# A change to a kernel

A Trainium2 kernel in raw Bass. Each change is traced through the code before it is run; then its result is given, and at the end why.

## The inputs

From the reference program:

~~~python
D_MODEL = 1024
BATCH = 1
SEQ = 512
DEPTH = 1
DEC_BATCH = 8
DEC_SEQ = 4
PAST_LEN = 1024
PAGE_SIZE = 128
EPS = 1e-6
SSD_HEAD_DIM = 64
SSD_INNER = D_MODEL
SSD_HEADS = SSD_INNER // SSD_HEAD_DIM
SSD_GROUPS = 4
SSD_HPG = SSD_HEADS // SSD_GROUPS
SSD_STATE = 128
SSD_CONV = 4
SSD_CHUNK = 128
SSD_CONV_DIM = SSD_INNER + 2 * SSD_GROUPS * SSD_STATE
ATT_HEADS = 8
ATT_HEAD_DIM = 128
ATT_KV_HEADS = 2
ATT_GROUP = ATT_HEADS // ATT_KV_HEADS
IDX_HEADS = 8
IDX_DIM = 64
TOPK_MAX = 256
Q_BLOCK = 128
N_BUCKETS = 32
MAX_DISTANCE = 128
SC_WIDTH = D_MODEL
SC_KERNEL = 3
N_EXPERT_GROUPS = 4
EXPERTS_PER_GROUP = 8
N_EXPERTS = N_EXPERT_GROUPS * EXPERTS_PER_GROUP
EXPERT_FF = 256
TOP_K_EXPERTS = 2
N_IN = sum(IN_SIZES)
kernel_name = "hybrid_ssd_dsa_shortconv_hmoe_step"
F32 = jnp.float32
~~~

The reference program's inputs, by name, type and shape:

~~~text
x_prompt: float32 [1, 512, 1024]
x_sample: float32 [8, 4, 1024]
c_prompt: float32 [1, 1024]
c_sample: float32 [8, 1024]
cache_k: float32 [1, 80, 128, 2, 128]
cache_v: float32 [1, 80, 128, 2, 128]
cache_kidx: float32 [1, 80, 128, 64]
state_ssm: float32 [1, 8, 16, 64, 128]
state_ssm_conv: float32 [1, 8, 3, 2048]
state_sc_conv: float32 [1, 8, 2, 1024]
page_table: int32 [8, 8]
ada_w: float32 [1, 1024, 6144]
ada_b: float32 [1, 6144]
norm1_w: float32 [1, 1024]
norm2_w: float32 [1, 1024]
w_in: float32 [1, 1024, 11352]
ssm_conv_w: float32 [1, 4, 2048]
ssm_conv_b: float32 [1, 2048]
ssm_dt_bias: float32 [1, 16]
ssm_a_log: float32 [1, 16]
ssm_d: float32 [1, 16]
ssm_norm_w: float32 [1, 1024]
sc_conv_w: float32 [1, 3, 1024]
rel_bias: float32 [32, 8]
w_out_ssm: float32 [1, 1024, 1024]
w_out_att: float32 [1, 1024, 1024]
w_out_sc: float32 [1, 1024, 1024]
w_o: float32 [1, 1024, 1024]
router_group_w: float32 [1, 1024, 4]
router_expert_w: float32 [1, 1024, 32]
exp_w_gate: float32 [1, 32, 1024, 256]
exp_w_up: float32 [1, 32, 1024, 256]
exp_w_down: float32 [1, 32, 256, 1024]
final_norm_w: float32 [1024]
~~~

## The kernel

This version passes the check below. Parts that the changes do not touch are left out, as marked.

~~~python
from contextlib import ExitStack
import numpy as np
import concourse.bass as bass
from concourse import mybir
F32 = mybir.dt.float32
I32 = mybir.dt.int32
U32 = mybir.dt.uint32
ACT = mybir.ActivationFunctionType
ALU = mybir.AluOpType
AX = mybir.AxisListType.X
P = 128
D = 1024
DC = D // P
SEQ = 512
QT = SEQ // P
NB, NS = 8, 4
NEW = NB * NS
NT = SEQ + NEW
HALF = NT // 2
NSEQ = 1 + NB
# ... lines 21 to 29 left out
H_SSD, P_SSD, N_SSD, G_SSD = 16, 64, 128, 4
# ... lines 31 to 37 left out
NE, FF = 32, 256
NG, EPG = 4, 8
NP = NE // 2
CAP = 64
# ... lines 42 to 71 left out
def shape_constants():
# ... lines 73 to 77 left out
    def put(name, a):
        full = np.zeros((P,) + a.shape[1:], np.float32)
# ... lines 80 to 105 left out
CONST_AT = {}
_at = 0
for _name, _a in shape_constants().items():
    CONST_AT[_name] = (_at, _a.shape[1])
    _at += _a.shape[1]
CONST_W = _at
# ... lines 112 to 119 left out
PARAM_W = _at
class Link:
    def __init__(self, eng, sem):
        self.eng, self.sem, self.n = eng, sem, 0
    def __call__(self, ins):
        ins.then_inc(self.sem, 1)
        self.n += 1
        self.eng.wait_ge(self.sem, self.n)
# ... lines 128 to 130 left out
    def at(self, start, *dims, parts=P, base=0):
        n = int(np.prod(dims))
        assert start + n <= self.size, (start, dims, self.size)
        v = self.t[base:base + parts, start:start + n]
        if len(dims) == 2:
            v = v.rearrange("p (a b) -> p a b", b=dims[1])
        if len(dims) == 3:
            v = v.rearrange("p (a b c) -> p a b c", b=dims[1], c=dims[2])
        return v
def build(nc, ins, outs):
    ctx = ExitStack()
    with ctx:
        in_use = []
        def sem(name):
            in_use.append(nc.alloc_semaphore(name=name))
            return in_use[-1]
# ... lines 147 to 151 left out
        A = Arena(ctx.enter_context(nc.sbuf_tensor("arena", [P, size], F32)), size)
# ... lines 153 to 156 left out
        a_const, a_param = take(CONST_W), take(PARAM_W)
        def const(name, parts=P):
            at, w = CONST_AT[name]
            return A.at(a_const + at, w, parts=parts)
# ... lines 161 to 163 left out
        mods = A.at(take(48 * NSEQ), 48, NSEQ)
        gain = A.at(take(2 * DC * NSEQ), 2, DC, NSEQ)
        c_silu = A.at(take(DC * 32), DC, 32)
        eps_col = A.at(take(2), 2)
# ... lines 168 to 173 left out
        xT = A.at(a_x, DC, NT)
        a_q = take(15 * NT)
# ... lines 176 to 191 left out
        psum = ctx.enter_context(nc.psum_tensor("psum", [P, 8, 512], F32))
        pair = [psum[:, 2 * i:2 * i + 2, 0:HALF] for i in range(4)]
        QUARTERS = tuple((NEW * j, NEW) for j in range(4))
        QUARTER = NT // 4
        def quarters(ap):
            return ap.rearrange("p (q n) -> p q n", q=4)
        def square_sum(pe, sq, c, bank):
            for q in range(4):
                mm = pe.matmul(psum[32 * q:32 * q + 32, bank, 0:QUARTER], lhsT=const("ones")[:, 0:32],
                               rhs=sq[:, c, q * QUARTER:(q + 1) * QUARTER], start=(c == 0), stop=(c == DC - 1))
            return mm
# ... lines 203 to 294 left out
        with nc.Block() as block:
            @block.sync
            def _(sp):
                sp.dma_start(A.at(a_param, PARAM_W), ins["params"]).then_inc(s_par, 16)
                for n in range(3):
                    load_tile(sp, n)
                sp.dma_start(A.at(a_const, CONST_W), ins["consts"]).then_inc(s_in, 16)
                sp.dma_start(xT, ins["x"]).then_inc(s_x, 16)
                for n in range(3, RING):
                    load_tile(sp, n)
                load_tiles(sp, RING, T_KI + RING)
            @block.scalar
            def _(act):
# ... lines 308 to 322 left out
                for c in range(DC):
                    act.wait_ge(s_xn, c + 1)
                    act.activation(hT[:, c, 0:SEQ], sqT[:, c, 0:SEQ], ACT.Identity,
                                   bias=mods[:, c, 0:1], scale=gain[:, 0, c, 0:1]).then_inc(s_h, 1)
# ... lines 327 to 373 left out
            def _(sp):
                sp.dma_start(page_tab[:], ins["page_table"]).then_inc(s_pt, 16)
                load_tiles(sp, T_KI + RING, T_Q)
                sp.wait_ge(s_ev2, 1)
                write(sp, outs["ki"], kiT[0:D_IDX, :])
                load_tiles(sp, T_Q, T_Z + RING)
                sp.wait_ge(s_ev2, 7)
                write(sp, outs["k"], kT)
                sp.wait_ge(s_ev2, 10)
                write(sp, outs["v"][:, 0:4, :], v_tok[:, 0:4, :])
                write(sp, outs["v"][0:NEW, 4, :], v_tok[0:NEW, 4, :])
            @block.gpsimd
            def _(pool):
                pool.wait_ge(s_pt, 16)
                for a in range(2):
                  with pool.Fori(0, NB // 2) as b:
                    of_seq = [pool.value_load(page_tab[0:1, bass.ds(b * PAGES + (a * (NB // 2) * PAGES + j), 1)],
                                              min_val=0, max_val=POOL - 1) for j in range(PAGES)]
                    for j in range(PAGES):
                        pool.dma_start(
                            kidx[64 * a:64 * a + 64, bass.ds(b, 1), j * PAGE:(j + 1) * PAGE].rearrange(
                                "p a n -> p (a n)"),
                            ins["pages_i"][bass.ds(of_seq[j], 1)].rearrange("a p n -> (a p) n"),
                        ).then_inc(s_kidx, 16)
            @block.tensor
            def _(pe):
# ... lines 400 to 438 left out
                for u in range(3):
                    _, bank = free_pair()
# ... lines 441 to 514 left out
            def _(dve):
# ... lines 516 to 519 left out
                for odd in range(2):
                    src = qiT[64 * odd:64 * odd + 64, :, SEQ:NT].rearrange("p j (b t) -> p b j t", t=NS)
# ... lines 522 to 531 left out
                for k, (qt, h) in enumerate(IDX_UNITS):
                    w = (qt + 1) * P
                    dve.wait_ge(s_relu, k + 1)
                    wcol = small[:, qt, 16 + h:17 + h]
# ... lines 536 to 544 left out
                        link(dve.tensor_tensor(dg, dg, const("future"), ALU.add))
# ... lines 546 to 576 left out
            def _(sp):
                load_tiles(sp, T_Z + RING, T_Z + RING + 48)
                sp.wait_ge(s_state, XBC)
                sp.dma_start(outs["conv"], conv_state).then_inc(s_convout, 16)
                load_tiles(sp, T_Z + RING + 48, T_SHORT + RING)
                sp.wait_ge(s_cgst, 8)
                write(sp, outs["sc_conv"], sc_state)
# ... lines 584 to 601 left out
            def _(pe):
# ... lines 603 to 644 left out
                def new_logits(kc):
# ... lines 646 to 652 left out
                    for b4 in range(4 if kc < 2 else 1):
                        for a in range(2):
                            lo, bank = 64 * a, 4 + 2 * (kc > 0) + a
# ... lines 656 to 697 left out
            def _(act):
                rest = SEQ - HALF
                def tile_out(u):
                    src = pair[u % 2]
# ... lines 702 to 757 left out
            def _(dve):
# ... lines 759 to 838 left out
                for u in range(N_MAIN + 2):
# ... lines 840 to 846 left out
                    if 3 <= u < 6:
# ... lines 848 to 850 left out
                        src = psum[0:NEW, 4 + kc % 2, 0:w]
# ... lines 852 to 898 left out
        def pages_in(eng, k):
            for u in range(0, 16, 4):
                src = ins["pages_k" if u % 8 < 4 else "pages_v"]
# ... lines 902 to 911 left out
            def _(sp):
                sp.wait_ge(s_convout, 16)
                for g in range(4):
                    sp.dma_start(snear[32 * g:32 * g + 32, :], slid(0, NS, 0, P + NS)).then_inc(s_nearl, 16)
                pages_in(sp, 0)
                sp.wait_ge(s_out, outs_written[0])
            @block.gpsimd
            def _(pool):
                pool.memset(qz, 0.0).then_inc(s_qz0, 1)
                pages_in(pool, 1)
# ... lines 922 to 1154 left out
        with nc.Block() as block:
            @block.gpsimd
            def _(pool):
                for m in range(XBC):
                    last = pool.tensor_copy(xn[:, m, :].rearrange("p (b t) -> p b t", t=NS),
                                            seq_new(xb[:, m, :], SEG_P, SEG_S, 0, NS))
                last.then_inc(s_xn, 1)
                pool.tensor_copy(shift_new.rearrange("p c (b t) -> p c b t", t=NS),
                                 mods[:, 24:32, 1:NSEQ].unsqueeze(3).to_broadcast([P, DC, NB, NS])).then_inc(s_shn, 1)
            @block.sync
            def _(sp):
                sp.dma_start(states, ins["state"].rearrange("n (b d) -> n b d", b=NB)).then_inc(s_st6, 16)
                load_tiles(sp, T_MERGE + RING, T_MERGE + 2 * RING)
                sp.wait_ge(s_post, NCU)
                write(sp, outs["ssm_p"], stT)
# ... lines 1170 to 1391 left out
            def _(pool):
                pool.wait_ge(s_csb, NCU)
                pool.wait_ge(s_xn, 1)
                pool.memset(cm7, 0.0).then_inc(s_cm0, 1)
                pool.wait_ge(s_cs7, 1)
                pool.wait_ge(s_dec, 1)
                for a, gp in ROUNDS7:
                    for j in (2, 3):
                        st = part_of(a, gp, j).rearrange("p (h n) -> p h n", n=P_SSD)
                        pool.tensor_tensor(st, st, decays_of(a, gp, j), ALU.mult).then_inc(s_stdec, 1)
# ... lines 1402 to 1472 left out
            def _(dve):
# ... lines 1474 to 1483 left out
                bc = lambda a: a[:, 4, :].unsqueeze(2).to_broadcast([P, H_SSD, P_SSD])
# ... lines 1485 to 1516 left out
            def _(sp):
                for b in range(NB):
                    sp.wait_ge(s_sud, 8 * (b // 4) + 4 + b % 4 + 1)
                    write(sp, outs["ssm_s"][:, b * D:(b + 1) * D], states[:, b, :])
            @block.sync
            def _(sp):
                sp.wait_ge(s_gy, 8)
                sp.dma_start(merged, short_dram.rearrange("m p n -> p m n")).then_inc(s_shin, 16)
                sp.wait_ge(s_out, outs_written[0])
                load_tiles(sp, T_MERGE + 2 * RING, T_END)
            @block.scalar
            def _(act):
# ... lines 1529 to 1535 left out
                for m in range(8):
                    act.wait_ge(s_gy, m + 1)
                    act.activation(sq8[:, m, :], zT[:, m, :], ACT.Square).then_inc(s_sq8, 1)
                for m in range(EARLY):
                    act.activation(early[:, 2 * m + 1, :], early[:, 2 * m + 1, :], ACT.Sigmoid).then_inc(s_eg, 1)
                for e in range(2):
                    sigmoid(e)
                    for g in (2 * e, 2 * e + 1):
# ... lines 1544 to 1546 left out
                        act.activation(halves(rs8[:, g % 2, :]), pair[2 + g % 2], ACT.Sqrt,
                                       bias=eps_col[:, 0:1], scale=1.0 / 256).then_inc(s_std8, 1)
# ... lines 1549 to 1579 left out
            def _(dve):
                link = Link(dve, v_link8)
                for m in range(8):
# ... lines 1583 to 1585 left out
                    dve.sem_inc(s_gy, 1)
# ... lines 1587 to 1595 left out
                for e in range(N_UNITS):
# ... lines 1597 to 1604 left out
                    if e < 2:
                        for g in (2 * e, 2 * e + 1):
                            rs = rs8[:, g % 2, :]
                            dve.wait_ge(s_std8, g + 1)
                            link(dve.reciprocal(rs, rs))
                            for m in (2 * g, 2 * g + 1):
                                dve.scalar_tensor_tensor(zT[:, m, :], zT[:, m, :],
                                                         param("ssm_norm")[:, m:m + 1], rs,
# ... lines 1613 to 1633 stand in the diff
        a_w = a_xb + DC * NT + 2 * D
        W_GU = 2 * DC * FF
        w_gu = [(A.at(a_q, W_GU), A.at(a_q + W_GU, W_GU)), (A.at(a_ring, W_GU), A.at(a_ring + W_GU, W_GU)),
                (A.at(a_h, W_GU), A.at(a_w - 192 - W_GU, W_GU))]
        w_dn = [A.at(a_w, 2, 2 * D), A.at(a_w + 4 * D, 2, 2 * D)]
        a_e = a_q + 8192
        xg = A.at(a_e, 2, D)
        xgT = A.at(a_e + 2048, 2, DC * P)
        yst = A.at(a_e + 4096, 2, D)
        actb = A.at(a_e + 6144, 2, FF)
        actT = A.at(a_e + 6656, 2, 2 * P)
        sil = A.at(a_e + 7168, 2, FF)
        tab_i = A.at(a_e + 7680, NP).bitcast(I32)
        gat_i = A.at(a_e + 7680 + NP, NP).bitcast(I32)
        assert a_e + 7680 + 2 * NP <= a_w - 192 - W_GU
        (s_sq11, s_ss11, s_std11, s_xs, s_xs7, s_xn, s_acc, s_hs11, s_rt, s_rl, s_ge, s_gi, s_pe2,
# ... lines 1650 to 1658 stand in the diff
        s_h2w = [sem(f"h2_written{i}") for i in range(4)]
        acc11 = A.at(a_e + 2048, NT)
        sq11 = A.at(a_e + 2048 + NT, 4, NT)
        a_r11 = a_w + 8 * D
        std11 = A.at(a_r11, P)
        std_new = A.at(a_r11 + P, NEW)
        lgT = A.at(a_r11 + 160, 256)
        lgT_new = A.at(a_r11 + 416, NEW, parts=36)
        rcol = A.at(a_r11 + 448, 5)
        dshift = A.at(a_r11 + 456, DC, NB)
        a_r = a_r11 + NT
        NR = 5
        W_LG = NE + 8
        lg = A.at(a_r, NR, W_LG)
        g8, e8 = A.at(a_r + 220, NR, 8), A.at(a_r + 260, NR, 8)
# ... lines 1674 to 1681 stand in the diff
        both = A.at(a_r + 1040, NR, NE)
        tmp32 = A.at(a_r + 1200, 2, NR, NE)
        rank = A.at(a_r + 1520, 2 * NR)
        p2 = A.at(a_r + 1530, NR)
        mx = A.at(a_r + 1567, 16)
        tabf = A.at(a_r + 1583, NP)
        pick = A.at(a_r + 1600, 2, 2 * NR, NE)
        slot_of = A.at(a_r + 2240, 2 * NR, CAP)
        xn11 = A.at(a_r + 2240, DC, NEW)
        pre = A.at(a_r + 2240 + 2 * NR * CAP, NR, NE)
        wtab = A.at(a_r + 2400 + 2 * NR * CAP, NP)
# ... lines 1693 to 1709 stand in the diff
                        pe.wait_ge(s_res, u - 3)
                    project(pe, T_O + u, pair[u % 4], merged).then_inc(w_used, 1)
            @block.vector
            def _(dve):
                link = Link(dve, v_link10)
                tmp = A.at(a_r + 2420 + 2 * NR * CAP, NEW)
                dve.wait_ge(s_x10, 16)
                rest = SEQ - HALF
                for m in range(8):
# ... lines 1719 to 1725 left out
                    dve.sem_inc(s_res, 1)
# ... lines 1727 to 1733 left out
            def _(act):
                act.activation(std11[:, 0:1], eps_col[:, 0:1], ACT.Sqrt)
                for c in range(DC):
# ... lines 1737 to 1739 left out
                    act.activation(sq11[:, c % 4, :], xT[:, c, :], ACT.Square).then_inc(s_sq11, 1)
# ... lines 1741 to 1744 left out
                for out, src in ((std11, psum[:, 1, 0:P]), (std_new, psum[:, 2, 0:NEW])):
                    act.activation(out, src, ACT.Sqrt, bias=eps_col[:, 0:1], scale=1.0 / D).then_inc(s_std11, 1)
                act.wait_ge(s_rl0, 1)
                act.activation(lgT[0:36, :], psum[0:36, 0, 0:256], ACT.Copy).then_inc(s_lgt, 1)
                def rows_out(i):
                    m = P if i < 4 else NEW
                    act.wait_ge(s_row_ps, i + 1)
# ... lines 1752 to 1755 left out
                    src = psum[0:m, b:b + 2, :]
                    out = row.rearrange("p (a n) -> p a n", n=512)
                    if i < 4:
                        act.activation(out, src, ACT.Identity, scale=rcol[:, i:i + 1]).then_inc(s_row_sb, 1)
                    else:
                        act.activation(out, src, ACT.Copy).then_inc(s_row_sb, 1)
                    act.wait_ge(s_row_sb, i + 1)
                    act.dma_start(h2_rows[i * P:i * P + m, :], row).then_inc(s_h2w[i % 4], 16)
# ... lines 1764 to 1767 left out
                act.activation(gexp, gexp, ACT.Exp).then_inc(s_ge, 1)
                act.wait_ge(s_pe2o, 1)
                act.activation(p2, p2, ACT.Exp).then_inc(s_pe2, 1)
            @block.tensor
            def _(pe):
# ... lines 1773 to 1800 left out
                pe.transpose(psum[0:NEW, 2, 2 * P:2 * P + NEW], std_new[0:NEW, :],
                             const("ident")[0:NEW, 0:NEW]).then_inc(s_rstd11, 1)
                pe.wait_ge(s_lgt, 3)
                for i in range(NR):
                    lo = 64 * (i // 2) if i < 4 else 0
                    src = lgT[lo:lo + 36, i % 2 * P:i % 2 * P + P] if i < 4 else lgT_new
                    at = (i % 2 if i < 4 else 2) * 36
                    pe.transpose(psum[0:src.shape[1], 7 if lo else 6, at:at + 36], src,
                                 const("ident")[lo:lo + 36, lo:lo + 36]).then_inc(s_rt, 1)
                def turn_rows(i):
                    m = P if i < 4 else NEW
                    if i >= 2:
                        pe.wait_ge(s_row_sb, i - 1)
# ... lines 1814 to 1830 left out
                pe.matmul(psum[:, 3, at:at + NE], lhsT=const("upto")[0:NEW, :],
                          rhs=both[0:NEW, 4, :], start=False, stop=True).then_inc(s_rank, 1)
                pe.matmul(psum[:, 2, 0:NE], lhsT=const("ones"), rhs=pre[:, 4, :], start=True, stop=False)
                pe.matmul(psum[:, 2, 0:NE], lhsT=const("ones")[0:NEW, :], rhs=both[0:NEW, 4, :],
                          start=False, stop=True).then_inc(s_rank, 1)
            @block.vector
            def _(dve):
# ... lines 1838 to 1848 left out
                dve.sem_inc(s_rcol, 1)
                dve.reciprocal(std_new, std_new).then_inc(s_rnew, 1)
# ... lines 1851 to 1864 left out
                bc = lambda a, *s: a.to_broadcast([P, *s])
                iota = const("iota")
# ... lines 1867 to 1880 left out
                dve.sem_inc(s_rl, 1)
# ... lines 1882 to 1889 left out
                dve.wait_ge(s_rank, 1)
# ... lines 1891 to 1896 left out
            def _(pool):
                pool.tensor_tensor(dshift, mods[:, 24:32, 1:NSEQ], mods[:, 24:32, 0:1].to_broadcast([P, DC, NB]),
                                   ALU.subtract).then_inc(p_link11, 1)
                pool.memset(xg, 0.0).then_inc(s_rows, 1)
# ... lines 1901 to 1912 left out
                by_token = new.rearrange("p c (b t) -> p c b t", t=NS)
                pool.tensor_tensor(by_token, by_token, dshift.unsqueeze(3).to_broadcast([P, DC, NB, NS]),
                                   ALU.add).then_inc(s_hs11, 1)
            def rounds(eng):
                eng.wait_ge(s_slot, 1)
                return eng.value_load(rounds_i[0:1, 0:1], min_val=1, max_val=ROUNDS)
            @block.sync
            def _(sp):
                def gate_up_in(r, p):
                    sp.wait_ge(s_gu, r * NP + (p if p >= GU else (2, 1, 1)[p]))
                    for e in range(2):
                        sp.dma_start(w_gu[p % GU][e], ins["w_gu"][2 * p + e]).then_inc(wgu_full[p % GU], 16)
                def down_in(r, p):
                    sp.wait_ge(s_dn, r * NP + (p + 1))
                    for e in range(2):
                        sp.dma_start(w_dn[p % 2][:, e, :], ins["w_down"][2 * p + e]).then_inc(wdn_full[p % 2], 16)
                trips = sp.to_reg(1)
                with sp.Fori(0, trips) as r:
# ... lines 1931 to 1935 left out
                    sp.wait_ge(s_slot, 1)
                    sp.reg_load(trips, rounds_i[0:1, 0:1])
                    sp.wait_ge(gath[0], r * (8 * NP) + 16)
                    for p in range(2, NP):
# ... lines 1940 to 1978 stand in the diff
                        mm = pe.transpose(psum[:, c // 4, (c % 4) * P:(c % 4) * P + P],
                                          xg[:, p % 2, c * P:c * P + P], const("ident"))
                    mm.then_inc(s_xps, 1)
                def gate_up(r, p):
                    k = p % 2
                    pe.wait_ge(s_xsb, r * NP + (p + 2))
# ... lines 1985 to 1990 stand in the diff
                            mm = pe.matmul(psum[CAP * e:CAP * e + CAP, 2 + k, :].rearrange("p (o f) -> p o f", o=2),
                                           lhsT=xgT[:, k, at:at + CAP], rhs=wv[:, c],
                                           start=(c == 0), stop=(c == DC - 1))
# ... lines 1994 to 2001 stand in the diff
                    k = p % 2
                    pe.wait_ge(s_asb, r * NP + (p + 1))
                    pe.wait_ge(wdn_full[k], r * (16 * NP) + (p // 2 * 32 + 32))
                    pe.wait_ge(s_yo, r * NP + (p + 1))
                    for h in range(2):
                        for f in range(2):
                            for e in range(2):
                                at = f * P + CAP * e
                                mm = pe.matmul(psum[CAP * e:CAP * e + CAP, 4 + h, :], lhsT=actT[:, k, at:at + CAP],
                                               rhs=w_dn[k][:, e, f * D + h * 512:f * D + h * 512 + 512],
                                               start=(f == 0), stop=(f == 1))
                    mm.then_inc(s_dn, 1)
                def slots(n, o):
# ... lines 2015 to 2021 stand in the diff
                            m = P if i < 4 else NEW
                            for e in range(2):
                                of_e = pick[0:m, o, NR * k + i].rearrange("p (a b) -> p a b", b=2)[:, :, e]
                                mm = pe.matmul(psum[CAP * e:CAP * e + CAP, 7, o * NP:o * NP + NP],
# ... lines 2026 to 2034 stand in the diff
                        if p + 1 < NP:
                            turn_x(r, p + 1)
# ... lines 2037 to 2045 stand in the diff
                    act.wait_ge(s_dn, r * NP + (p + 1))
                    for e in range(2):
                        act.dma_start(w_dn[p % 2][:, e, :], ins["w_down"][2 * p + e]).then_inc(wdn_full[p % 2], 16)
                with act.Fori(0, rounds(act)) as r:
                    for p in range(NP):
                        k = p % 2
                        act.wait_ge(s_gu, r * NP + (p + 3))
                        act.activation(sil[:, k, :], psum[:, 2 + k, 0:FF], ACT.Silu).then_inc(s_silu12, 1)
# ... lines 2054 to 2060 stand in the diff
                    k = p % 2
                    dve.wait_ge(s_silu12, r * NP + (p + 1))
                    dve.tensor_tensor(actb[:, k, :], sil[:, k, :], psum[:, 2 + k, FF:2 * FF],
                                      ALU.mult).then_inc(s_act, 1)
# ... lines 2065 to 2074 stand in the diff
                                      ALU.is_equal).then_inc(s_onehot, 1)
                def x_out(r, p):
                    dve.wait_ge(s_xps, r * NP + (p + 3))
                    dve.tensor_tensor(xgT[:, p % 2, :].rearrange("p (c n) -> p c n", n=P),
                                      psum[:, 0:2, :].rearrange("p a (c n) -> p (a c) n", n=P),
                                      mods[:, 24:32, 0:1].to_broadcast([P, DC, P]), ALU.add).then_inc(s_xsb, 1)
                def places(n):
                    dve.wait_ge(s_tabps, n)
                    dve.tensor_scalar(tabf, psum[:, 7, 0:NP], float(NO_ROW), None, ALU.add).then_inc(s_tabf, 1)
                    dve.wait_ge(s_tabf, n)
# ... lines 2085 to 2090 stand in the diff
                    dve.wait_ge(s_wtab, n)
                link = Link(dve, v_link12)
                bc = lambda a, *s: a.to_broadcast([P, *s])
                dve.wait_ge(s_hs11, 2)
                one_hot_slots()
                dve.wait_ge(s_rank, 2)
                link(dve.tensor_reduce(mx[:, 0:1], psum[:, 2, 0:NE], AX, ALU.max))
                link(dve.scalar_tensor_tensor(mx[:, 1:ROUNDS], const("iota")[:, 1:ROUNDS], float(CAP),
                                              bc(mx[:, 0:1], ROUNDS - 1), ALU.mult, ALU.is_lt))
                link(dve.tensor_reduce(mx[:, 0:1], mx[:, 1:ROUNDS], AX, ALU.add))
                link(dve.tensor_scalar(mx[:, 0:1], mx[:, 0:1], 1.0, None, ALU.add))
                dve.tensor_copy(rounds_i, mx[:, 0:1]).then_inc(s_slot, 1)
# ... lines 2103 to 2229 stand in the diff
                for c in range(DC):
                    dve.scalar_tensor_tensor(quarters(sq13[:, c, :]), quarters(xT[:, c, :]),
                                             param("final")[:, c:c + 1], psum[:, 2:6, 0:QUARTER],
                                             ALU.mult, ALU.mult).then_inc(s_y13, 1)
def inputs_of(x_prompt, x_sample, c_prompt, c_sample, cache_k, cache_v, cache_kidx, state_ssm, state_ssm_conv,
# ... lines 2235 to 2261 left out
    weights = np.concatenate(stream, 0)
# ... lines 2263 to 2287 left out
    pages_i = ci.transpose(0, 2, 1)
    state = f(state_ssm)[0].transpose(3, 0, 1, 2).reshape(N_SSD, NB * D)
    w_gu = np.stack([f(exp_w_gate)[0], f(exp_w_up)[0]], 1)
    w_gu = w_gu.reshape(NE, 2, DC, P, FF).transpose(0, 3, 1, 2, 4).reshape(NE, P, 2 * DC * FF)
# ... lines 2292 to 2297 stand in the diff
        "conv": (P, XBC, 27), "sc_conv": (P, 8, 18), "ssm_s": (N_SSD, NB * D)}
def launch(nc, arrays):
    ins = {k: nc.dram_tensor(f"in_{k}", a.shape, mybir.dt.from_np(a.dtype), kind="ExternalInput").ap()
           for k, a in arrays.items()}
    outs = {k: nc.dram_tensor(f"out_{k}", s, F32, kind="ExternalOutput").ap() for k, s in OUTS.items()}
    build(nc, ins, outs)
# ... lines 2304 to 2326 left out
~~~

## The check

Each version is built for the chip and then run in the instruction-level simulator with its race detector on. The run must end, and the outputs must be finite and agree with the reference within bounds. A version can fail by a data race, a semaphore race, a deadlock, NaN or inf, wrong values, a read of memory that it has not written, or a refusal by the build. The simulator fills memory that was never written with NaN and refuses most reads of bytes that still belong to an earlier tile.

## Change 1, to the kernel above

~~~diff
--- before.py
+++ after.py
@@ -1613,21 +1613,23 @@
                                                          ALU.mult, ALU.mult).then_inc(s_ya, 1)
         s_x10, s_res = sem("x_again"), sem("residual_done")
         v_link10 = sem("dve_link10")
-        s_scattered = sem("all_rows_scattered")
         def by_seq(a):
             return a.rearrange("p (b t) -> p b t", t=NS)
         def per_seq(cols):
             return cols[:, 1:NSEQ].unsqueeze(2).to_broadcast([P, NB, NS])
-        (s_onehot, s_idx, s_gath, s_scat, s_rows, s_wgu, s_wdn, s_xps, s_xsb, s_gu, s_act, s_silu12, s_aps,
+        (s_onehot, s_idx, s_gath, s_oh, s_rows, s_wgu, s_wdn, s_xps, s_xsb, s_gu, s_act, s_silu12, s_aps,
          s_asb) = (sem(n) for n in (
-            "slot_onehot", "gather_index", "rows_gathered", "rows_scattered", "rows_cleared", "wgu_loaded",
+            "slot_onehot", "gather_index", "rows_gathered", "slot_tokens_ready", "rows_cleared", "wgu_loaded",
             "wdown_loaded", "x_turned", "x_out", "gate_up", "act_ready", "silu_ready", "act_turned", "act_out"))
         s_tabf, s_tabi, s_rankdown = sem("table_rows"), sem("table_index"), sem("ranks_lowered")
+        s_gatf, s_gsum, s_wsum, s_wone, s_wtwo = (sem(n) for n in (
+            "table_tokens", "groups_summed", "weights_summed", "weights_one", "weights_two"))
         s_wtab, v_link12 = sem("weights_out"), sem("dve_link12")
-        s_dn, s_yo, s_gath1, s_scat1, s_wgu1, s_wdn1, s_passed = (sem(n) for n in (
-            "down_ready", "y_staged", "rows_gathered1", "rows_scattered1", "wgu_loaded1", "wdown_loaded1",
-            "dma_may_start"))
-        gath, scat, wdn_full = (s_gath, s_gath1), (s_scat, s_scat1), (s_wdn, s_wdn1)
+        s_dn, s_yo, s_gath1, s_wgu1, s_wdn1, s_passed = (sem(n) for n in (
+            "down_ready", "y_staged", "rows_gathered1", "wgu_loaded1", "wdown_loaded1", "dma_may_start"))
+        s_pc, s_pa, s_nt, s_row = (sem(n) for n in (
+            "piece_in_psum", "piece_added", "new_piece_gated", "token_row_loaded"))
+        gath, wdn_full = (s_gath, s_gath1), (s_wdn, s_wdn1)
         wgu_full = (s_wgu, s_wgu1, sem("wgu_loaded2"))
         GU = 3
         GU_USES = [len(range(k, NP, GU)) for k in range(GU)]
@@ -1650,9 +1652,9 @@
          s_pe2o) = (sem(n) for n in (
             "squares2", "square_sums2", "std2", "scaled_x", "scaled_x7", "scaled_new", "squares_added", "h2_sample",
             "router_logits", "router_logits_out", "group_exp", "group_args", "expert_exp", "expert_args"))
-        s_row_ps, s_row_sb, s_rank, s_slot, s_tabps, s_tabw, s_round, s_pickw = (sem(n) for n in (
+        s_row_ps, s_row_sb, s_rank, s_slot, s_tabps, s_tabw, s_pickw = (sem(n) for n in (
             "rows_in_psum", "rows_in_sbuf", "ranks_in_psum", "rounds_ready", "table_in_psum", "weights_in_psum",
-            "round_may_start", "weights_picked"))
+            "weights_picked"))
         s_lgt, s_rl0, s_rstd11, s_rcol, s_pre, s_rnew = (sem(n) for n in (
             "logits_turned_out", "logits_in_psum", "std2_turned", "rstd2_columns", "earlier_blocks", "rstd2_new"))
         v_link11, p_link11 = sem("dve_link11"), sem("pool_link11")
@@ -1674,8 +1676,6 @@
         gi8, ei8 = A.at(a_r + 300, NR, 8), A.at(a_r + 340, NR, 8)
         gif, eif = A.at(a_r + 380, NR, 1), A.at(a_r + 385, NR, 2)
         goh = A.at(a_r + 395, NR, NG)
-        gexp = A.at(a_r + 415, NR, NG)
-        gsum = A.at(a_r + 435, NR)
         masked = A.at(a_r + 440, NR, NE)
         pen = A.at(a_r + 600, NR, NG)
         full = [A.at(a_r + 720 + 160 * k, NR, NE) for k in range(2)]
@@ -1693,17 +1693,31 @@
         wcol = A.at(a_param + PARAM_AT["conv_prev"][0], 2, NR)
         a_keep = a_param + PARAM_AT["conv_prev"][0] + 16
         rounds_i = A.at(a_keep + 20, 1).bitcast(I32)
+        gexp = A.at(a_keep + 40, NR, NG)
+        gsum = A.at(a_keep + 60, NR)
+        gatf = A.at(a_keep + 72, NP)
+        oh = A.at(a_r11, 2, NT)
+        assert a_r11 + 2 * NT <= a_r + 600
+        tn = A.at(a_r + 1040, DC, NEW)
+        a_row = a_const + CONST_AT["future"][0]
+        token_row = A.at(a_row, NT)
+        assert a_row + NT <= a_const + CONST_AT["iota"][0]
+        PIECES = DC + 1
+        LAGGED = (NP - 2) * PIECES
+        IN_ROUND = LAGGED + 1 + PIECES
+        AHEAD = 8
         rows11 = A.at(a_xb + DC * NT - 2 * D, 4, D)
         h2_rows = nc.dram_tensor("h2_rows", [NT, D], F32).ap()
-        y_rows = nc.dram_tensor("y_rows", [2 * NT, D], F32).ap()
         with nc.Block() as block:
             @block.sync
             def _(sp):
                 sp.dma_start(xT, ins["x"]).then_inc(s_x10, 16)
+                sp.dma_start(token_row, ins["token_row"]).then_inc(s_row, 16)
             @block.tensor
             def _(pe):
                 pe.sem_inc(s_gu, 2)
                 pe.sem_inc(s_dn, 2)
+                pe.sem_inc(s_pa, AHEAD)
                 for u in range(8):
                     tile_ready(pe, T_O + u)
                     if u >= 4:
@@ -1940,39 +1954,29 @@
                         gate_up_in(r, p)
             @block.gpsimd
             def _(pool):
-                pool.sem_inc(s_round, 1)
                 pool.sem_inc(s_xps, 2)
-                last_token, last_row = pool.to_reg(NT - 1), pool.to_reg(2 * NT - 1)
-                n_rounds = rounds(pool)
+                last_token = pool.to_reg(NT - 1)
+                trips = pool.to_reg(1)
                 for k, n in enumerate((2, 1, 1, 1)):
                     pool.wait_ge(s_h2w[k], 16 * n)
-                with pool.Fori(0, n_rounds) as r:
+                with pool.Fori(0, trips) as r:
+                    pool.wait_ge(s_slot, 1)
+                    pool.reg_load(trips, rounds_i[0:1, 0:1])
                     pool.wait_ge(s_idx, r + 1)
                     pool.wait_ge(s_rows, 1)
-                    for p in range(NP + 3):
+                    for p in range(NP):
                         k = p % 2
-                        if p < NP:
-                            pool.wait_ge(s_xps, r * NP + (p + 1))
-                            pool.sem_inc(s_passed, 1)
-                            pool.indirect_dma_start(
-                                out=xg[:, k, :], out_offset=None, in_=h2_rows,
-                                in_offset=bass.IndirectOffsetOnAxis(gat_i[:, p:p + 1], 0),
-                                bounds_check=last_token, oob_is_err=False).then_inc(gath[k], 16)
-                        if p >= 3:
-                            k = (p - 3) % 2
-                            pool.wait_ge(s_yo, r * NP + (p - 1))
-                            pool.sem_inc(s_passed, 1)
-                            pool.indirect_dma_start(
-                                out=y_rows, out_offset=bass.IndirectOffsetOnAxis(tab_i[:, p - 3:p - 2], 0),
-                                in_=yst[:, k, :], in_offset=None,
-                                bounds_check=last_row, oob_is_err=False).then_inc(scat[k], 16)
-                    pool.wait_ge(scat[0], r * (8 * NP) + 8 * NP)
-                    pool.wait_ge(scat[1], r * (8 * NP) + 8 * NP)
-                    pool.sem_inc(s_round, 1)
-                pool.sem_inc(s_scattered, 1)
+                        pool.wait_ge(s_xps, r * NP + (p + 1))
+                        pool.sem_inc(s_passed, 1)
+                        pool.indirect_dma_start(
+                            out=xg[:, k, :], out_offset=None, in_=h2_rows,
+                            in_offset=bass.IndirectOffsetOnAxis(gat_i[:, p:p + 1], 0),
+                            bounds_check=last_token, oob_is_err=False).then_inc(gath[k], 16)
             @block.tensor
             def _(pe):
                 def turn_x(r, p):
+                    if p == 0:
+                        pe.wait_ge(s_pa, r * IN_ROUND + AHEAD)
                     pe.wait_ge(gath[p % 2], r * (8 * NP) + (p // 2 * 16 + 16))
                     pe.wait_ge(s_xsb, r * NP + (p + 1))
                     for c in range(DC):
@@ -1985,6 +1989,9 @@
                     pe.wait_ge(wgu_full[p % GU], r * (32 * GU_USES[p % GU]) + (p // GU * 32 + 32))
                     pe.wait_ge(s_act, r * NP + (p + 1))
                     for c in range(DC):
+                        if p >= 2 and c >= 3:
+                            for j in ((0, 1), (2, 3), (4, 5), (6, 7), (8,))[c - 3]:
+                                piece(r, p - 2, j)
                         for e in range(2):
                             wv = w_gu[p % GU][e].rearrange("p (o c f) -> p c o f", o=2, c=DC)
                             at = c * P + CAP * e
@@ -1994,8 +2001,9 @@
                     mm.then_inc(s_gu, 1)
                 def turn_act(r, p):
                     pe.wait_ge(s_act, r * NP + (p + 3))
+                    pe.wait_ge(s_xsb, r * NP + (p + 3 if p + 1 < NP else p + 2))
                     for f in range(2):
-                        mm = pe.transpose(psum[:, 6, f * P:f * P + P], actb[:, p % 2, f * P:f * P + P],
+                        mm = pe.transpose(psum[:, 0, f * P:f * P + P], actb[:, p % 2, f * P:f * P + P],
                                           const("ident"))
                     mm.then_inc(s_aps, 1)
                 def down(r, p):
@@ -2015,7 +2023,7 @@
                     if o == 0:
                         pe.wait_ge(s_onehot, n)
                     else:
-                        pe.wait_ge(s_pickw, 1)
+                        pe.wait_ge(s_pickw, n)
                         pe.wait_ge(s_idx, n)
                     for k in range(2):
                         for i in range(NR):
@@ -2026,9 +2034,49 @@
                                                lhsT=slot_of[0:m, NR * k + i, :], rhs=of_e,
                                                start=(k == 0 and i == 0), stop=(k == 1 and i == NR - 1))
                     mm.then_inc((s_tabps, s_tabw)[o], 1)
-                slots(1, 0)
-                slots(1, 1)
-                with pe.Fori(0, rounds(pe)) as r:
+                def of_chunk(k, c, bank, start, stop):
+                    return pe.matmul(psum[:, bank, :], lhsT=yst[:, k, c * P:c * P + P], rhs=oh[:, k, 0:SEQ],
+                                     start=start, stop=stop)
+                def of_new(k, bank):
+                    for c in range(DC):
+                        mm = pe.matmul(psum[:, bank, c * NEW:c * NEW + NEW], lhsT=yst[:, k, c * P:c * P + P],
+                                       rhs=oh[:, k, SEQ:NT], start=True, stop=True)
+                    mm.then_inc(s_pc, 1)
+                def staged(r, p):
+                    pe.wait_ge(s_yo, r * NP + (p + 2))
+                    pe.wait_ge(s_oh, r * NP + (p + 1))
+                def piece(r, p, j):
+                    n = p * PIECES + j
+                    if j == 0:
+                        staged(r, p)
+                    pe.wait_ge(s_pa, r * IN_ROUND + (AHEAD + n - 1))
+                    if j < DC:
+                        of_chunk(p % 2, j, 6 + n % 2, True, True).then_inc(s_pc, 1)
+                    else:
+                        of_new(p % 2, 6 + n % 2)
+                def last_down(r):
+                    staged(r, NP - 2)
+                    for c in range(3):
+                        of_chunk(0, c, 1 + c, True, False)
+                    down(r, NP - 1)
+                    pe.wait_ge(s_pa, r * IN_ROUND + (AHEAD + LAGGED))
+                    of_new(0, 7)
+                    of_chunk(0, 3, 0, True, False)
+                    staged(r, NP - 1)
+                    of_chunk(1, 0, 1, False, True).then_inc(s_pc, 1)
+                    of_new(1, 4)
+                    for c in range(1, 4):
+                        of_chunk(1, c, (2, 3, 0)[c - 1], False, True).then_inc(s_pc, 1)
+                    for c, bank, added in ((4, 5, 0), (5, 7, 1), (6, 1, 2), (7, 2, 4)):
+                        pe.wait_ge(s_pa, r * IN_ROUND + (AHEAD + LAGGED + added))
+                        of_chunk(0, c, bank, True, False)
+                        of_chunk(1, c, bank, False, True).then_inc(s_pc, 1)
+                trips = pe.to_reg(1)
+                with pe.Fori(0, trips) as r:
+                    slots(r + 1, 0)
+                    pe.wait_ge(s_slot, 1)
+                    pe.reg_load(trips, rounds_i[0:1, 0:1])
+                    slots(r + 1, 1)
                     turn_x(r, 0)
                     for p in range(NP):
                         gate_up(r, p)
@@ -2037,9 +2085,7 @@
                         if p:
                             down(r, p - 1)
                         turn_act(r, p)
-                    down(r, NP - 1)
-                    slots(r + 2, 0)
-                    slots(r + 2, 1)
+                    last_down(r)
             @block.scalar
             def _(act):
                 def down_in(r, p):
@@ -2054,7 +2100,7 @@
                         if 1 <= p < NP - 1:
                             down_in(r, p + 1)
                         act.wait_ge(s_aps, r * NP + (p + 1))
-                        act.activation(actT[:, k, :], psum[:, 6, 0:2 * P], ACT.Copy).then_inc(s_asb, 1)
+                        act.activation(actT[:, k, :], psum[:, 0, 0:2 * P], ACT.Copy).then_inc(s_asb, 1)
             @block.vector
             def _(dve):
                 def mix(r, p):
@@ -2065,10 +2111,38 @@
                 def y_out(r, p):
                     k = p % 2
                     dve.wait_ge(s_dn, r * NP + (p + 3))
-                    if p >= 2:
-                        dve.wait_ge(scat[k], r * (8 * NP) + p // 2 * 16)
-                    dve.tensor_scalar(yst[:, k, :].rearrange("p (a n) -> p a n", n=512), psum[:, 4:6, :],
-                                      wtab[:, p:p + 1], None, ALU.mult).then_inc(s_yo, 1)
+                    dve.tensor_copy(yst[:, k, :].rearrange("p (a n) -> p a n", n=512),
+                                    psum[:, 4:6, :]).then_inc(s_yo, 1)
+                def tokens_of(r, p):
+                    dve.tensor_scalar(oh[:, p % 2, :], token_row, gatf[:, p:p + 1], wtab[:, p:p + 1],
+                                      ALU.is_equal, ALU.mult).then_inc(s_oh, 1)
+                def chunk_added(c, bank):
+                    dst = xT[:, c, 0:SEQ]
+                    dve.scalar_tensor_tensor(dst, psum[:, bank, :], mods[:, 40 + c, 0:1], dst, ALU.mult,
+                                             ALU.add).then_inc(s_pa, 1)
+                def new_added(n, bank):
+                    dve.tensor_tensor(
+                        tn.rearrange("p c (b t) -> p c b t", t=NS),
+                        psum[:, bank, 0:DC * NEW].rearrange("p (c b t) -> p c b t", b=NB, t=NS),
+                        mods[:, 40:48, 1:NSEQ].unsqueeze(3).to_broadcast([P, DC, NB, NS]),
+                        ALU.mult).then_inc(s_nt, 1)
+                    dve.wait_ge(s_nt, n)
+                    dve.tensor_tensor(xT[:, :, SEQ:NT], xT[:, :, SEQ:NT], tn, ALU.add).then_inc(s_pa, 1)
+                def pieces_added(r, p):
+                    for j in range(PIECES):
+                        n = p * PIECES + j
+                        dve.wait_ge(s_pc, r * IN_ROUND + (n + 1))
+                        if j < DC:
+                            chunk_added(j, 6 + n % 2)
+                        else:
+                            new_added(r * NP + (p + 1), 6 + n % 2)
+                def last_added(r):
+                    for k, c in enumerate((0, None, 1, 2, 3, 4, 5, 6, 7)):
+                        dve.wait_ge(s_pc, r * IN_ROUND + (LAGGED + k + 2))
+                        if c is None:
+                            new_added(r * NP + NP, 4)
+                        else:
+                            chunk_added(c, (1, 2, 3, 0, 5, 7, 1, 2)[c])
                 def one_hot_slots():
                     dve.tensor_tensor(slot_of, const("iota").unsqueeze(1).to_broadcast([P, 2 * NR, CAP]),
                                       rank.unsqueeze(2).to_broadcast([P, 2 * NR, CAP]),
@@ -2085,6 +2159,24 @@
                     dve.tensor_copy(tab_i, tabf).then_inc(s_tabi, 1)
                     dve.wait_ge(s_tabi, n)
                     dve.tensor_scalar(gat_i, tab_i, 1, None, ALU.logical_shift_right).then_inc(s_idx, 1)
+                    dve.wait_ge(s_idx, n)
+                    dve.tensor_copy(gatf, gat_i).then_inc(s_gatf, 1)
+                    dve.wait_ge(s_gatf, n)
+                def row_weights(n):
+                    dve.wait_ge(s_ge, 1)
+                    dve.tensor_reduce(gsum, gexp, AX, ALU.add).then_inc(s_gsum, 1)
+                    dve.wait_ge(s_gsum, n)
+                    dve.wait_ge(s_pe2, 1)
+                    dve.scalar_tensor_tensor(mx[:, 0:NR], p2, 1.0, gsum, ALU.add, ALU.mult).then_inc(s_wsum, 1)
+                    dve.wait_ge(s_wsum, n)
+                    dve.reciprocal(wcol[:, 0, :], mx[:, 0:NR]).then_inc(s_wone, 1)
+                    dve.wait_ge(s_wone, n)
+                    dve.tensor_tensor(wcol[:, 1, :], wcol[:, 0, :], p2, ALU.mult).then_inc(s_wtwo, 1)
+                    dve.wait_ge(s_wtwo, n)
+                    for k in range(2):
+                        last = dve.tensor_tensor(pick[:, 1, NR * k:NR * k + NR], full[k],
+                                                 bc(wcol[:, k, :].unsqueeze(2), NR, NE), ALU.mult)
+                    last.then_inc(s_pickw, 1)
                 def weights(n):
                     dve.wait_ge(s_tabw, n)
                     dve.tensor_copy(wtab, psum[:, 7, NP:2 * NP]).then_inc(s_wtab, 1)
@@ -2103,127 +2195,61 @@
                 dve.tensor_tensor(gexp, lg[:, :, NE:NE + NG], bc(g8[:, :, 0:1], NR, NG),
                                   ALU.subtract).then_inc(s_gi, 1)
                 dve.tensor_tensor(p2, e8[:, :, 1], e8[:, :, 0], ALU.subtract).then_inc(s_pe2o, 1)
-                places(1)
-                dve.wait_ge(s_ge, 1)
-                link(dve.tensor_reduce(gsum, gexp, AX, ALU.add))
-                dve.wait_ge(s_pe2, 1)
-                link(dve.scalar_tensor_tensor(mx[:, 0:NR], p2, 1.0, gsum, ALU.add, ALU.mult))
-                link(dve.reciprocal(wcol[:, 0, :], mx[:, 0:NR]))
-                link(dve.tensor_tensor(wcol[:, 1, :], wcol[:, 0, :], p2, ALU.mult))
-                for k in range(2):
-                    last = dve.tensor_tensor(pick[:, 1, NR * k:NR * k + NR], full[k],
-                                             bc(wcol[:, k, :].unsqueeze(2), NR, NE), ALU.mult)
-                last.then_inc(s_pickw, 1)
-                weights(1)
                 dve.sem_inc(s_act, 2)
                 dve.sem_inc(s_yo, 1)
                 dve.sem_inc(s_xsb, 1)
+                dve.wait_ge(s_row, 16)
                 with dve.Fori(0, rounds(dve)) as r:
+                    places(r + 1)
+                    row_weights(r + 1)
+                    weights(r + 1)
                     x_out(r, 0)
                     for p in range(NP):
+                        if p >= 2:
+                            pieces_added(r, p - 2)
                         mix(r, p)
                         if p + 1 < NP:
                             x_out(r, p + 1)
+                        tokens_of(r, p)
                         if p:
                             y_out(r, p - 1)
+                    dve.wait_ge(s_pc, r * IN_ROUND + (LAGGED + 1))
+                    new_added(r * NP + (NP - 1), 7)
                     y_out(r, NP - 1)
+                    last_added(r)
                     dve.tensor_scalar(rank, rank, float(-CAP), None, ALU.add).then_inc(s_rankdown, 1)
                     dve.wait_ge(s_rankdown, r + 1)
                     one_hot_slots()
-                    dve.wait_ge(s_round, r + 2)
-                    places(r + 2)
-                    weights(r + 2)
-            s_yc, s_yc2, s_yt, s_yres, s_sq13, s_ss13, s_std13, s_y13, s_r13, s_rs13 = (sem(n) for n in (
-                "y_rows_added", "y_rows_added2", "y_rows_turned", "y_residual", "squares3",
-                "square_sums3", "std3", "y_ready", "rstd3_ready", "rstd3_spread"))
-            v_link13 = sem("dve_link13")
-            s_yrs = [sem(f"y_rows_loaded{i}") for i in range(NR)]
-            yr = A.at(a_q, NR, 2 * D)
-            sq13 = A.at(a_q + NR * 2 * D, DC, NT)
-            rq13 = A.at(a_q + NR * 2 * D + DC * NT, QUARTER)
-            tmp13 = A.at(a_q + NR * 2 * D + DC * NT + QUARTER, DC, NEW)
-            ORDER = (0, 1, 4, 2, 3)
-            BY_POOL = (1, 3)
-            def turned(c, i):
-                if i == 4:
-                    return psum[:, 0, c * NEW:c * NEW + NEW]
-                at = c % 2 * 256 + i % 2 * P
-                return psum[:, 4 * (i // 2) + c // 2, at:at + P]
+            s_sq13, s_ss13, s_std13, s_y13, s_r13, s_rs13 = (sem(n) for n in (
+                "squares3", "square_sums3", "std3", "y_ready", "rstd3_ready", "rstd3_spread"))
+            sq13 = A.at(a_q, DC, NT)
+            rq13 = A.at(a_q + DC * NT, QUARTER)
             @block.sync
             def _(sp):
-                sp.wait_ge(s_scattered, 1)
-                for i in ORDER:
-                    m = P if i < 4 else NEW
-                    sp.dma_start(yr[0:m, i, :], y_rows[2 * i * P:2 * i * P + 2 * m, :].rearrange(
-                        "(p w) n -> p (w n)", w=2)).then_inc(s_yrs[i], 16)
                 for c in range(DC):
                     sp.wait_ge(s_y13, c + 1)
                     write(sp, outs["y"][:, c, :], sq13[:, c, :])
                 sp.wait_ge(s_out, outs_written[0])
             @block.tensor
             def _(pe):
-                for n, i in enumerate(ORDER):
-                    m = P if i < 4 else NEW
-                    if i in BY_POOL:
-                        pe.wait_ge(s_yc2, BY_POOL.index(i) + 1)
-                    else:
-                        pe.wait_ge(s_yc, [k for k in ORDER if k not in BY_POOL].index(i) + 1)
-                    if i == 4:
-                        pe.wait_ge(s_yres, DC)
-                    for c in range(DC):
-                        mm = pe.transpose(turned(c, i), yr[0:m, i, c * P:c * P + P], const("ident", m)[:, 0:m])
-                    mm.then_inc(s_yt, 1)
                 for c in range(DC):
-                    pe.wait_ge(s_sq13, DC + c + 1)
-                    mm = square_sum(pe, sq13, c, 1)
+                    pe.wait_ge(s_sq13, c + 1)
+                    mm = square_sum(pe, sq13, c, 6)
                 mm.then_inc(s_ss13, 1)
                 pe.wait_ge(s_r13, 1)
                 spread_quarters(pe, rq13, 2).then_inc(s_rs13, 1)
             @block.scalar
             def _(act):
-                act.wait_ge(s_scattered, 1)
                 act.activation(rq13[:, 0:1], eps_col[:, 0:1], ACT.Sqrt)
+                n_rounds = rounds(act)
                 for c in range(DC):
-                    act.wait_ge(s_yres, c + 1)
-                    act.activation(sq13[:, c, 0:256], xT[:, c, 0:256], ACT.Square).then_inc(s_sq13, 1)
-                for c in range(DC):
-                    act.wait_ge(s_yres, DC + 1 + c + 1)
-                    act.activation(sq13[:, c, 256:NT], xT[:, c, 256:NT], ACT.Square).then_inc(s_sq13, 1)
+                    act.wait_ge(s_pa, n_rounds * IN_ROUND + (AHEAD - 7 + c))
+                    act.activation(sq13[:, c, :], xT[:, c, :], ACT.Square).then_inc(s_sq13, 1)
                 act.wait_ge(s_ss13, 1)
-                act.activation(rq13, psum[:, 1, 0:QUARTER], ACT.Sqrt, bias=eps_col[:, 0:1],
+                act.activation(rq13, psum[:, 6, 0:QUARTER], ACT.Sqrt, bias=eps_col[:, 0:1],
                                scale=1.0 / D).then_inc(s_std13, 1)
-            @block.gpsimd
-            def _(pool):
-                for i in BY_POOL:
-                    pool.wait_ge(s_yrs[i], 16)
-                    a, b = yr[:, i, 0:D], yr[:, i, D:2 * D]
-                    pool.tensor_tensor(a, a, b, ALU.add).then_inc(s_yc2, 1)
             @block.vector
             def _(dve):
-                link = Link(dve, v_link13)
-                def rows_added(i):
-                    m = P if i < 4 else NEW
-                    dve.wait_ge(s_yrs[i], 16)
-                    a, b = yr[0:m, i, 0:D], yr[0:m, i, D:2 * D]
-                    dve.tensor_tensor(a, a, b, ALU.add).then_inc(s_yc, 1)
-                def residual(half):
-                    dve.wait_ge(s_yt, 2 if half == 0 else NR)
-                    for c in range(DC):
-                        dst = xT[:, c, 256 * half:256 * half + 256]
-                        src = psum[:, 4 * half + c // 2, c % 2 * 256:c % 2 * 256 + 256]
-                        dve.scalar_tensor_tensor(dst, src, mods[:, 40 + c, 0:1], dst, ALU.mult,
-                                                 ALU.add).then_inc(s_yres, 1)
-                rows_added(0)
-                rows_added(4)
-                residual(0)
-                rows_added(2)
-                dve.wait_ge(s_yt, 3)
-                by_token = lambda a: a.rearrange("p c (b t) -> p c b t", t=NS)
-                link(dve.tensor_tensor(
-                    by_token(tmp13), psum[:, 0, 0:DC * NEW].rearrange("p (c b t) -> p c b t", b=NB, t=NS),
-                    mods[:, 40:48, 1:NSEQ].unsqueeze(3).to_broadcast([P, DC, NB, NS]), ALU.mult))
-                dve.tensor_tensor(xT[:, :, SEQ:NT], xT[:, :, SEQ:NT], tmp13, ALU.add).then_inc(s_yres, 1)
-                residual(1)
                 dve.wait_ge(s_std13, 1)
                 dve.reciprocal(rq13, rq13).then_inc(s_r13, 1)
                 dve.wait_ge(s_rs13, 1)
@@ -2292,6 +2318,7 @@
     w_down = f(exp_w_down)[0].reshape(NE, 2, P, D).transpose(0, 2, 1, 3).reshape(NE, P, 2 * D)
     arrays = {"weights": weights, "params": params, "consts": np.concatenate(list(shape_constants().values()), 1),
               "x": feat(x), "pages_k": pages_k, "pages_v": pages_v, "pages_i": pages_i, "state": state,
+              "token_row": np.broadcast_to(np.arange(NT, dtype=np.float32), (P, NT)),
               "page_table": f(page_table).reshape(1, -1), "w_gu": w_gu, "w_down": w_down}
     return {k: np.ascontiguousarray(v) for k, v in arrays.items()}
 OUTS = {"y": (P, DC, NT), "k": (P, 2, NT), "v": (P, 5, 256), "ki": (D_IDX, NT), "ssm_p": (N_SSD, D),
~~~

### Trace

1. The diff, in order.
- Semaphores: the scatter set and `s_scattered` go. `s_oh`, `s_pc`, `s_pa`, `s_nt`, `s_row`, `s_gatf`, `s_gsum`, `s_wsum`, `s_wone` and `s_wtwo` come in. `s_round` goes.
- Arena: `gexp` and `gsum` move to `a_keep`; `gatf`, `oh`, `tn` and `token_row` are new; `y_rows` goes.
- Block 10: loads `token_row`; PE adds `AHEAD` = 8 to `s_pa`.
- Pool: scatters go; gathers only.
- PE: `turn_x(r, 0)` gains an `s_pa` wait; `gate_up` interleaves `piece`; `turn_act` moves from bank 6 to bank 0; `last_down` replaces the last `down`; `slots` moves into the loop.
- ACT: `actT` is copied from bank 0.
- DVE: `tokens_of`, `pieces_added`, `last_added` and `row_weights`; `y_out` becomes a copy.
- Tail: `xT` is already complete; square sums go to bank 6; `token_row` is a new input.

2. Counts. `PIECES` = 9, `LAGGED` = 14·9 = 126, `IN_ROUND` = 136. `s_pc` per round: 126 pieces, `of_new(0,7)`, chunk 0, `of_new(1,4)`, chunks 1–3 and chunks 4–7 give 126+1+1+1+3+4 = 136. `s_pa` per round: 126, then `new_added(...,7)`, then 9 in `last_added`, again 136. They agree.

3. Lagged pieces in banks 6 and 7. Piece n waits `AHEAD + n - 1`, so pieces 0..n-2 have been added and bank 6+n%2 is free. First trip n=0 needs 7, and 8 is already there. For n=60 it needs 67, meaning 59 added (0..58), and 58 was the bank's last user. n=125 (bank 7) needs 132, so 0..123 are added.
Could DVE and PE starve each other? At trip p, DVE waits for pieces p-2 before `mix(p)`. PE issues them inside `gate_up(p)`, which needs only `mix(p-2)`, `x_out(p)`, `y_out(p-2)` and `tokens_of(p-2)`, all from earlier DVE trips. No cycle.

4. `yst` and `oh` reuse. `y_out(p-1)` overwrites the slot of p-3, whose pieces DVE added at the start of trip p-1. `tokens_of(p)` overwrites the `oh` slot of p-2 after `pieces_added(r, p-2)`. Both are in order by `s_pc`.

5. Overlays. `oh` covers `a_r11` to `a_r`+544, over `lg`, `g8`, `e8`, `lgT`, `rcol` and `dshift`. DVE reads `lg`, `g8` and `e8` before the loop, and waits `s_hs11` for Pool. `tn` spans `a_r`+1040..1296, over `both`, whose PE reads end by `s_rank` 2, and part of `tmp32`. `token_row` lies between `future` and `iota`; the constants' order is left out.

6. `turn_act` in bank 0. That bank also holds `turn_x`'s first 512 columns. `turn_act(p)` waits `s_xsb` for p+3; with one initial increment that is `x_out(0..p+1)`, so the turned rows of p+1 have been read out before bank 0 is overwritten. At p=15 it asks 17, all sixteen. That direction is covered.

7. The other direction: ACT reads bank 0 with `act.activation(actT[:, k, :], psum[:, 0, 0:2 * P], ACT.Copy)`, counted by `s_asb`. Which PE write to bank 0 comes next, and does it wait for that read? The PE order is `gate_up(p)`, `turn_x(p+1)`, `down(p-1)`, `turn_act(p)`. So after `turn_act(0)` come `gate_up(1)`, `turn_x(2)`, and only then `down(0)`. The sole `s_asb` wait for actT(0), `pe.wait_ge(s_asb, r * NP + (p + 1))`, stands in `down(0)`, after `turn_x(2)`.

8. Does an indirect chain order ACT's copy(0) before `turn_x(2)`, in round 0?
- `gate_up(1)` waits `s_xsb` 3 (`x_out(1)`), `wgu_full`, and `s_act` 2, met by the initial value. `x_out(1)` follows `mix(0)`, which needs Silu(0). Silu(0) comes before copy(0) on ACT, so it says nothing of the copy.
- `turn_x(2)` waits `gath[0]` 32 and `s_xsb` 3. Gather 2 waits `s_xps` 3, which is `turn_x(0)` done. Pool waits nothing from ACT there.
- `wgu_full` is filled by SP after `s_gu`; `turn_x` does not touch `w_dn`.
ACT's next signal after copy(0), apart from `s_asb`, is Silu(1), seen by `mix(1)`, and the first `s_xsb` after that is `x_out(2)`, which itself needs `turn_x(2)`. Nothing closes it.

9. A middle trip, p=6, where pieces now stand between. After `turn_act(6)`, `gate_up(7)` runs pieces of pair 5: waits are `s_yo` 7 (`y_out(5)`, from `down(5)`, which needed copy(5)), `s_oh` 6, and `s_pa` from DVE's `pieces_added(5)` at the start of trip 7, before `mix(7)`. None follows copy(6). Then `turn_x(8)` writes all of bank 0, waiting `s_xsb` 9 = `x_out(7)`, which followed `mix(6)`. Same gap, each trip from 0 to 13. At p=14 no `turn_x(16)` exists and `down(14)` precedes `turn_act(15)`; at p=15 `down(15)` waits before `of_chunk(0, 3, 0)`.
The bytes coincide: the copy reads columns 0:256 of bank 0, and `turn_x` chunks c=0,1 write just those. The Trainium skill's PSUM page says TensorE writing and ScalarE reading one bank × quadrant at once is a collision which the hardware does not arbitrate. `gate_up` usually spends long enough to hide the overlap, but duration is not an order.

10. Remaining places. `last_down`: banks 1, 2 and 3 take k=0 halves after `s_act` 18 (`mix(15)`), and k=1 adds with `start=False`; no other start hits those banks between. Bank 4 waits `s_yo` 17. Bank 7 waits added 1, bank 1 added 2, and bank 2 added 4 (chunk 1 in). Tail: c=0 waits 136n+1, meaning chunk 0 and the new columns are added; c=7 waits 136n+8. `row_weights` waits each of its own stages by n. `gatf` and `wtab` are both fp32 scalars. Empty slots get no matching token as long as `NO_ROW` halved exceeds 543; its value is left out.

11. Weighing. Counts, accumulation and the tail close. The unclosed access is PE's `turn_x(p+2)` overwriting bank 0 while ACT may still read the turned activations of p. It holds from the first trip of round 0. Values would likely be right on a lucky schedule, but the race detector has no semaphore path to connect the two. A data race on PSUM bank 0 is the forecast.

Verdict before the run: it fails with a data race (chance of passing: 8 in 100).

### Result

The version failed with a data race.

~~~text
PsumBankConflict: PSUM bank conflict (core 0): PE WRITE(psum) and the earlier Activation READ(psum) both use PSUM bank 0, partitions 0-31, and nothing orders them: the earlier instruction is Activation instruction #492 and engine PE is only synchronized with Activation instructions through #491.
Prior Instruction I-11189 : ACT Activation wait:S[act_turned]>=R[Activation_tmp_11186] out=[dt.float32@arena_set+35606:[[53120, 128], [1, 256]]] in=[dt.float32@psum_set:[[4096, 128], [1, 256]], 0, 1, 0] func=ActivationFunctionType.Copy  update:S[act_out]++1
Current Instruction I-9766 :  PE Matmult wait:S[x_out]>=R[PE_tmp_9733] out=[dt.float32@psum_set:[[4096, 128], [1, 128]]] in=[dt.float32@arena_set:[[53120, 128], [1, 128]], dt.float32@arena_set+28950:[[53120, 128], [1, 128]]] start_tensor_calc=True stop_tensor_calc=True is_transpose=True tile_size=(128, 128) tile_position=(0, 0) 
~~~

## Trying a fix

Steps 7 to 9 found this: the Activation Copy I-11189 (#492, waiting on act_turned) reads columns 0:256 of bank 0, and the PE transpose I-9766, waiting on x_out, is `turn_x` writing there. PE is synchronized only through #491. `turn_x(r, p)` must wait for the copy of pair p-2, `s_asb` at `r * NP + (p - 1)`.

~~~diff
--- before.py
+++ after.py
@@ -1978,4 +1978,6 @@
                     if p == 0:
                         pe.wait_ge(s_pa, r * IN_ROUND + AHEAD)
+                    if p >= 2:
+                        pe.wait_ge(s_asb, r * NP + (p - 1))
                     pe.wait_ge(gath[p % 2], r * (8 * NP) + (p // 2 * 16 + 16))
                     pe.wait_ge(s_xsb, r * NP + (p + 1))
~~~

Copy of pair p-2 is increment `r * NP + (p - 1)` of `s_asb`, so the wait orders each overwrite. It closes no cycle: that copy needs `turn_act(p-2)` and, for its preceding `down_in(p-1)`, `down(p-3)`, both issued earlier on PE. `turn_x(r, 0)` is covered by the previous `down(r, NP - 1)`, and `turn_x(r, 1)` precedes this round's copies' first hazard only after it. What remains is a second fault in left-out lines, such as the constants under `token_row`. Chance of passing: 82 in 100.

The patched version passed the check.

The run confirms that the added `s_asb` wait cures the fault; it was not run on a chip. The wait gives up only the overlap of `turn_x(r, p)` with the copy of pair p-2. The forecast's "only after it" is garbled: `turn_x(r, 1)` is issued before `turn_act(r, 0)`, so no copy of this round precedes it. Its "What remains is a second fault" was a guess at left-out lines, and the run shows none. The `down` that covers `turn_x(r, 0)` is that of the round before, `down(r - 1, NP - 1)`; `down(r, NP - 1)` comes later.

## Why change 1 failed

In the expert loop of the kernel before the change, bank 6 was written only by `turn_act(p)`, after `down(p-1)` had waited for copy p-1. Moved to bank 0, the copy lost that protection against `turn_x`.

The rule, from the Trainium skill's PSUM page, is that two engines on one bank and quadrant need an order. That page says the hardware does not arbitrate and that colliding reads mostly get wrong data, so on a chip the copy could read wrong data whenever the two overlap; this was not run.

The trace in hindsight. The forecast before the first run was right, by the real cause. Step 8 decided it by showing that `s_xsb` 3 reaches Silu(0) but not the copy, and the gap does run for p from 0 to 13.

One sentence of step 3 is too narrow: `gate_up(p)` does not need only values from earlier DVE trips. From j = 2 on, its pieces also wait on `s_pa` for pieces that DVE adds in the same trip, and `gate_up(p)` waits on `wgu_full` as well. The "No cycle" there still stands, because DVE adds each piece before it waits for the next.

Step 9's remark that `gate_up` usually hides the overlap is a guess about time. Steps 5 and 10 leave the constants' order and `NO_ROW` to left-out lines. The patched version passes with one added wait, so the simulator run found no fault in the overlays, the 136 counts, `last_down` or the tail.

To carry over. When a PSUM tile is moved into a bank that another PE write already uses, check that each later PE write to that bank is ordered after the moved tile's reader, by a wait that stands before the write in PE's order or by a chain through other engines. Check the other direction too, as step 6 does: the moved tile's own write must be ordered after the readers of what the bank held before.
